# Two-layer decoder trunk: gated linear attention, softmax attention and SwiGLU feed-forward

A Trainium2 kernel in Tile, and a series of changes to it. Each change is traced through the code, then its result is given.

The kernel runs 256 tokens, as two blocks of 128, through two layers of a mixer (gated linear attention plus softmax attention) and a gated feed-forward network. Weight pieces are loaded by nc.sync into 3 raw slots, split by nc.scalar and nc.vector into a high and a low part in 9 "wh" and 9 "wl" slots, and multiplied on nc.tensor in three matmuls per output. `Pacer` interleaves generators: each yield of the projection loop is one step, at which due tasks are traced and `pump` splits and loads further pieces. `manual_schedule()` keeps every queue in traced order, so what can block is a slot whose last reader stands later in the trace.

## The inputs

The reference program's inputs, by name, type and shape:

~~~text
x: float32 [1, 256, 1024]
mix_pre_norm: float32 [2, 1024]
mix_post_norm: float32 [2, 1024]
ffn_pre_norm: float32 [2, 1024]
ffn_post_norm: float32 [2, 1024]
w_in: float32 [2, 1024, 3088]
gla_w_gate_up: float32 [2, 16, 256]
gla_b_gate: float32 [2, 256]
gla_out_norm: float32 [2, 512]
attn_out_norm: float32 [2, 512]
w_out: float32 [2, 1024, 1024]
w_gate: float32 [2, 1024, 2816]
w_up: float32 [2, 1024, 2816]
w_down: float32 [2, 2816, 1024]
~~~

## The kernel

This version passes the check below.

~~~python
import math
from contextlib import ExitStack
import numpy as np
import concourse.bacc as bacc
import concourse.bass as bass
import concourse.tile as tile
from concourse import mybir
from concourse._compat import with_exitstack
from concourse.bass_utils import run_bass_kernel_spmd
from concourse.masks import make_identity
F32 = mybir.dt.float32
R32 = mybir.dt.float32r
I32 = mybir.dt.int32
AF = mybir.ActivationFunctionType
ALU = mybir.AluOpType
PSUM = bass.MemoryType.PSUM
P = 128
S = 256
D = 1024
L = 2
H = 8
HD = 64
AW = 512
GH = 4
GDK = 64
GDV = 128
RANK = 16
CH = 64
IN_W = 3088
DFF = 2816
ROPE = 16
TAU = 16.0
EPS = 1e-6
NEG = -1e30
LEVELS = (16, 8, 4, 2, 1)
FF_CHUNKS = (512, 512, 512, 512, 384, 384)
AHEAD = 6
LOAD_STEPS = 5
NW = 9
NRAW = 3
NWARM = 6
UNITS0 = [(n, j) for n in ("gqk", "aq", "ak", "gr", "gv", "av") for j in range(2)]
UNITS1 = [("gqk", 0), ("aq", 0), ("gqk", 1), ("aq", 1)] + UNITS0[4:]
DELAY = {
    "pre_tp": 1, "post_var": 2, "post_add": 1,
    "gla_tp": 1, "gla_z": 2, "gla_ls": 2, "gla_dve": 1, "gla_gram": 1,
    "go_mm": 1, "go_sq": 1, "go_var": 2, "go_r": 1, "go_tp": 1,
    "gate1": 2, "gate2": 1, "gate3": 1,
    "rope": 1, "rope_tp": 2, "score0": 1, "score_sm": 1, "prob_tp": 3, "group": 2,
    "ao_mm": 1, "ao_n": 1, "ao_sq": 1, "ao_var": 1, "ao_r": 1, "ao_tp": 1,
    "hid_tp": 2, "hid_tp_late": 17,
}
class Pacer:
    def __init__(self):
        self.now = 0
        self.tasks = []
        self.pumps = []
    def spawn(self, gen, delay=0):
        if delay > 0:
            self.tasks.append([self.now + delay, len(self.tasks), gen])
        else:
            self._advance(gen)
    def _advance(self, gen):
        for d in gen:
            if d > 0:
                self.tasks.append([self.now + d, len(self.tasks), gen])
                return
    def step(self):
        self.now += 1
        due = [t for t in self.tasks if t[0] <= self.now]
        self.tasks = [t for t in self.tasks if t[0] > self.now]
        for t in sorted(due, key=lambda t: (t[0], t[1])):
            self._advance(t[2])
        for p in self.pumps:
            p()
@with_exitstack
def trunk(ctx: ExitStack, tc: tile.TileContext, io: dict):
    nc = tc.nc
    const = ctx.enter_context(tc.tile_pool(name="const", bufs=1))
    wpool = ctx.enter_context(tc.tile_pool(name="wpool", bufs=NW))
    sb = ctx.enter_context(tc.tile_pool(name="sb", bufs=2))
    ps = ctx.enter_context(tc.tile_pool(name="ps", bufs=2, space=PSUM))
    ctx.enter_context(tc.manual_schedule())
    pace = Pacer()
    def bank(tag, name):
        return ps.tile([P, 512], F32, tag=tag, bufs={"mm": 2, "tp": 2, "ac": 4}[tag], name=name)
    def t2(name):
        return sb.tile([P, 512], F32, tag="t2", bufs=5, name=name)
    def small(name, n=1):
        return sb.tile([P, n], F32, tag="small", bufs=20, name=name)
    queue = []
    def add(key, srcs, rows, n):
        step = max(1, 1056 // n)
        for k0 in range(0, rows, step):
            queue.append((key, k0, min(step, rows - k0), n, srcs))
    for l in range(L):
        w_in, w_out = io["w_in"][l], io["w_out"][l]
        add((l, "gqk"), [w_in[:, 1536:2048], w_in[:, 3072:3088]], 8, 528)
        for name, c0 in (("aq", 0), ("ak", 512), ("gr", 2560), ("gv", 2048), ("av", 1024)):
            add((l, name), [w_in[:, c0:c0 + 512]], 8, 512)
        add((l, "wo_g"), [w_out[512:1024, :]], 4, 1024)
        add((l, "wo_a"), [w_out[0:512, :]], 4, 1024)
        f0 = 0
        for c, fw in enumerate(FF_CHUNKS):
            add((l, "gate", c), [io["w_gate"][l][:, f0:f0 + fw]], 8, fw)
            add((l, "up", c), [io["w_up"][l][:, f0:f0 + fw]], 8, fw)
            if c:
                add((l, "down", c - 1), [io["w_down"][l][f0 - FF_CHUNKS[c - 1]:f0, :]],
                    FF_CHUNKS[c - 1] // P, 1024)
            f0 += fw
        last = len(FF_CHUNKS) - 1
        add((l, "down", last), [io["w_down"][l][f0 - FF_CHUNKS[last]:f0, :]],
            FF_CHUNKS[last] // P, 1024)
    where = {}
    for i, q in enumerate(queue):
        where.setdefault(q[0], []).append(i)
    raws, parts, issued = [], [], []
    uses = [0] * len(queue)
    freed = [None] * len(queue)
    front = [0]
    def load_next():
        key, k0, kk, n, srcs = queue[len(raws)]
        raw = wpool.tile([P, kk, n], F32, tag="raw", bufs=NRAW, name="raw")
        c0 = 0
        for src in srcs:
            w = src.shape[1]
            nc.sync.dma_start(raw[:, :, c0:c0 + w],
                              src[k0 * P:(k0 + kk) * P, :].rearrange("(k p) n -> p k n", p=P))
            c0 += w
        raws.append(raw)
        issued.append(pace.now)
    def split_next():
        key, k0, kk, n, srcs = queue[len(parts)]
        raw = raws[len(parts)]
        hi = wpool.tile([P, kk, n], R32, tag="wh", name="wh")
        lo = wpool.tile([P, kk, n], R32, tag="wl", name="wl")
        nc.scalar.activation(hi, raw, AF.Copy)
        nc.vector.tensor_tensor(lo, raw, hi.bitcast(F32), op=ALU.subtract)
        parts.append((hi, lo))
    def can_split():
        i = len(parts)
        if i >= len(queue) or i >= len(raws):
            return False
        if pace.now - issued[i] < LOAD_STEPS:
            return False
        return i < NW or (freed[i - NW] is not None and freed[i - NW] < pace.now)
    def pump():
        if can_split() and len(parts) <= front[0] + AHEAD:
            split_next()
        while len(raws) < len(queue) and len(raws) < len(parts) + NRAW:
            load_next()
    def need(i):
        front[0] = max(front[0], i)
        while len(parts) <= i:
            if len(raws) <= i:
                load_next()
            split_next()
        return parts[i]
    def project(key, xt, outs, first=True, last=True, col_outer=False):
        idx = where[key]
        steps = []
        for i in idx:
            _, k0, kk, n, _ = queue[i]
            for k in range(kk):
                for o in range(len(outs)):
                    steps.append((o if col_outer else 0, i, k0, k, o))
        if col_outer:
            steps.sort()
        nk = sum(queue[i][2] for i in idx)
        cols, c = [], 0
        for o in outs:
            cols.append(slice(c, c + o.shape[-1]))
            c += o.shape[-1]
        left = {i: queue[i][2] * len(outs) for i in idx}
        for _, i, k0, k, o in steps:
            hi, lo = need(i)
            xh, xl = xt[k0 + k]
            w_h, w_l = hi[:, k, cols[o]], lo[:, k, cols[o]]
            f = first and k0 + k == 0
            e = last and k0 + k == nk - 1
            nc.tensor.matmul(outs[o], xh, w_h, start=f, stop=False)
            nc.tensor.matmul(outs[o], xh, w_l, start=False, stop=False)
            nc.tensor.matmul(outs[o], xl, w_h, start=False, stop=e)
            left[i] -= 1
            if left[i] == 0:
                uses[i] += 1
                if uses[i] == 2:
                    freed[i] = pace.now
            if outs[o].shape[-1] > 300 or o % 2:
                yield
    def gain(src, n, tag, bufs, eng=None):
        t = sb.tile([P, n], F32, tag=tag, bufs=bufs, name=tag)
        (eng or nc.sync).dma_start(t, bass.AP(tensor=src.tensor, offset=src.offset,
                                              ap=[[0, P], [1, n]]))
        return t
    gains = []
    for l in range(L):
        gains += [io["mix_pre_norm"][l], io["mix_post_norm"][l],
                  io["ffn_pre_norm"][l], io["ffn_post_norm"][l]]
    gtiles = {}
    def load_gain(i):
        if i < len(gains):
            gtiles[i] = gain(gains[i], D, "gain", 2)
    def rstd_of(parts_, n):
        v = small("var", n)
        if len(parts_) == 1:
            nc.vector.tensor_scalar(v, parts_[0], EPS, None, op0=ALU.add)
        else:
            nc.vector.scalar_tensor_tensor(v, parts_[0], EPS, parts_[1], op0=ALU.add, op1=ALU.add)
        r = small("rstd", n)
        nc.gpsimd.tensor_tensor(r, v, nhalf[:, :n], op=ALU.pow)
        return r
    def transpose_pe(src, t0, m, name):
        tp = bank("tp", f"tp_{name}")
        for i in range(m):
            nc.tensor.transpose(tp[:, i * P:(i + 1) * P],
                                src[:, (t0 + i) * P:(t0 + i + 1) * P], ident)
        return tp.rearrange("p (k t) -> p k t", t=P)[:, :m, :]
    def split_x(tv, m, j, name):
        hi = sb.tile([P, 4, P], R32, tag=f"xt{j}", bufs=6, name=f"xh_{name}")
        lo = sb.tile([P, 4, P], R32, tag=f"xt{j}", bufs=6, name=f"xl_{name}")
        nc.scalar.activation(hi[:, :m, :], tv, AF.Copy)
        nc.vector.tensor_tensor(lo[:, :m, :], tv, hi[:, :m, :].bitcast(F32), op=ALU.subtract)
        return [(hi[:, i, :], lo[:, i, :]) for i in range(m)]
    def pre_norm(j, gi, out):
        g = gtiles[gi]
        hx = sb.tile([P, D], F32, tag="wide", bufs=2, name="hx")
        xt = []
        tvs = []
        for i in range(2):
            c = slice(i * 512, (i + 1) * 512)
            nc.vector.tensor_tensor(hx[:, c], h[j][:, c], g[:, c], op=ALU.mult)
        for i in range(2):
            yield DELAY["pre_tp"] if i == 0 else 0
            tvs.append(transpose_pe(hx, 4 * i, 4, "x"))
            xt += split_x(tvs[i], 4, j, "x")
        if j == 1 and gi:
            load_gain(gi + 2)
        ms = small("ms")
        nc.scalar.activation(hx, h[j], AF.Square, scale=1.0 / 32.0, accum_out=ms)
        out[j] = (xt, rstd_of([ms], 1))
    def post_norm(j, banks, gi, then):
        g = gtiles[gi]
        ms, ts = [], []
        for i in range(2):
            t = t2("pn")
            junk = t2("sq")
            m = small("msh")
            nc.scalar.activation(junk, banks[i], AF.Square, scale=1.0 / 32.0, accum_out=m)
            nc.vector.tensor_tensor(t, banks[i], g[:, i * 512:(i + 1) * 512], op=ALU.mult)
            ms.append(m)
            ts.append(t)
        yield DELAY["post_var"]
        r = rstd_of(ms, 1)
        yield DELAY["post_add"]
        for i in range(2):
            c = slice(i * 512, (i + 1) * 512)
            nc.vector.scalar_tensor_tensor(h[j][:, c], ts[i], r, h[j][:, c],
                                           op0=ALU.mult, op1=ALU.add)
            if then is None:
                nc.sync.dma_start(io["out"][0, j * P:(j + 1) * P, c], h[j][:, c])
        if j == 1:
            load_gain(gi + 2)
        if then is not None:
            yield from then
    def mixer(l, xin, xout):
        gi = 4 * l
        st = [dict() for _ in range(2)]
        mixed = [[None] * 8 for _ in range(2)]
        gup = sb.tile([RANK + 1, 256], F32, tag="gup", bufs=1, name="gup")
        g_attn = g_gla = None
        def row_gains():
            nonlocal g_gla
            nc.sync.dma_start(gup[0:RANK, :], io["gla_w_gate_up"][l])
            nc.sync.dma_start(gup[RANK:RANK + 1, :], io["gla_b_gate"][l:l + 1, :])
            g_gla = gain(io["gla_out_norm"][l], AW, "ghead", 1)
        def attn_gain():
            nonlocal g_attn
            g_attn = gain(io["attn_out_norm"][l], AW, "ghead", 1)
        def copy_out(src, j, t):
            nc.scalar.activation(t, src, AF.Copy, scale=xin[j][1])
            return t
        def rows(hd):
            return slice((hd % 2) * GDK, (hd % 2 + 1) * GDK)
        def col(hd, t0):
            return (hd // 2) * P + t0
        def gla(j, qk):
            s = st[j]
            qks = sb.tile([P, 529], F32, tag="qks", bufs=1, name="qks")
            nc.gpsimd.memset(qks[:, 528:529], 1.0)
            for i in range(2):
                copy_out(qk[i][:, :264], j, qks[:, i * 264:(i + 1) * 264])
            yield DELAY["gla_tp"]
            ltp = bank("tp", "ltp")
            nc.tensor.transpose(ltp[0:RANK + 1, 0:P], qks[:, 512:529], ident)
            lowt = sb.tile([RANK + 1, P], F32, tag="lowt", bufs=2, name="lowt")
            nc.vector.tensor_copy(lowt, ltp[0:RANK + 1, 0:P])
            tp = bank("tp", "tp_gqk")
            for i, c in enumerate((2, 3, 0, 1)):
                nc.tensor.transpose(tp[:, i * P:(i + 1) * P], qks[:, c * P:(c + 1) * P], ident)
            kq = sb.tile([P, 512], F32, tag="kq", bufs=2, name="kq")
            nc.vector.tensor_copy(kq[:, 0:256], tp[:, 0:256])
            nc.scalar.activation(kq[:, 256:512], tp[:, 256:512], AF.Copy, scale=GDK ** -0.5)
            yield DELAY["gla_z"]
            zb = bank("tp", "z")
            for p in range(2):
                nc.tensor.matmul(zb[:, p * P:(p + 1) * P], gup[:, p * P:(p + 1) * P], lowt,
                                 start=True, stop=True)
            z = zb[:, 0:256]
            e = sb.tile([P, 256], F32, tag="lsig", bufs=1, name="lsig")
            nc.scalar.activation(e, z, AF.Abs)
            nc.scalar.activation(e, e, AF.Exp, scale=-1.0)
            nc.scalar.activation(e, e, AF.Ln, bias=1.0)
            yield DELAY["gla_ls"]
            nc.vector.scalar_tensor_tensor(e, z, 0.0, e, op0=ALU.min, op1=ALU.subtract)
            b = sb.tile([P, 256], F32, tag="decay", bufs=1, name="decay")
            nc.vector.tensor_tensor_scan(b, scanm, e, 0.0, op0=ALU.mult, op1=ALU.add)
            b3 = b.rearrange("p (a t) -> p a t", t=P)
            exs = [sb.tile([P, 4, 256], F32, tag="wide", bufs=2, name=f"ex{i}") for i in range(2)]
            def ex(i):
                return exs[i // 4][:, i % 4, :]
            order = (32,) + LEVELS
            for i, ll in enumerate(order):
                bv = b.rearrange("p (n w l) -> p n w l", w=2, l=ll)
                ev = ex(i).rearrange("p (n w l) -> p n w l", w=2, l=ll)
                n = 256 // (2 * ll)
                ref = bv[:, :, 0, ll - 1:ll].to_broadcast([P, n, ll])
                nc.vector.tensor_tensor(ev[:, :, 0, :], ref, bv[:, :, 0, :], op=ALU.subtract)
                nc.vector.tensor_tensor(ev[:, :, 1, :], bv[:, :, 1, :], ref, op=ALU.subtract)
                if i % 2:
                    yield DELAY["gla_dve"]
                if i == 3:
                    nc.scalar.activation(exs[0], exs[0], AF.Exp, scale=1.0 / TAU)
            e64 = ex(6).rearrange("p (a t) -> p a t", t=P)
            bl0 = b3[:, :, CH - 1:CH]
            bl1 = b3[:, :, P - 1:P]
            nc.vector.tensor_tensor(e64[:, :, 0:CH], bl0.to_broadcast([P, 2, CH]),
                                    b3[:, :, 0:CH], op=ALU.subtract)
            nc.vector.tensor_copy(e64[:, :, CH:P], b3[:, :, CH:P])
            xa = ex(7).rearrange("p (a t) -> p a t", t=P)
            if j == 0:
                nc.vector.tensor_tensor(xa[:, :, 0:CH], e64[:, :, 0:CH],
                                        bl1.to_broadcast([P, 2, CH]), op=ALU.add)
                nc.vector.tensor_tensor(xa[:, :, CH:P], bl1.to_broadcast([P, 2, CH]),
                                        b3[:, :, CH:P], op=ALU.subtract)
            else:
                nc.vector.tensor_copy(xa[:, :, 0:CH], b3[:, :, 0:CH])
                nc.vector.tensor_tensor(xa[:, :, CH:P], b3[:, :, CH:P],
                                        bl0.to_broadcast([P, 2, CH]), op=ALU.add)
            nc.scalar.activation(exs[1], exs[1], AF.Exp, scale=1.0 / TAU)
            yield DELAY["gla_dve"]
            for i, ll in enumerate(order + (64,)):
                n = 256 // (2 * ll)
                mixv = bass.AP(tensor=kq.tensor, offset=kq.offset,
                               ap=[kq.ap[0], [2 * ll, n], [256 + ll, 2], [1, ll]])
                ev = ex(i).rearrange("p (n w l) -> p n w l", w=2, l=ll)
                nc.vector.tensor_tensor(ev, ev, mixv, op=ALU.mult)
                if i % 2:
                    yield DELAY["gla_dve"]
            half = kq[:, 0:256] if j == 0 else kq[:, 256:512]
            cross = sb.tile([P, 256], F32, tag=f"cross{j}", bufs=1, name=f"cross{j}")
            nc.vector.tensor_tensor(cross, half, ex(7), op=ALU.mult)
            s["cross"] = cross
            yield DELAY["gla_gram"]
            nlev = len(LEVELS) + 1
            fine = [bank("ac", f"fine{r}") for r in range(2)]
            for i in range(nlev):
                for hd in range(GH):
                    r = rows(hd)
                    o0 = i * 64 + (hd // 2) * 32
                    for g in range(4):
                        cc = col(hd, 32 * g)
                        if i < len(LEVELS):
                            lt = ex(1 + i)[r, cc:cc + 32]
                            rt = lt
                        else:
                            lt = kq[r, cc:cc + 32]
                            rt = kq[r, 256 + cc:256 + cc + 32]
                        nc.tensor.matmul(fine[hd % 2][32 * g:32 * g + 32, o0:o0 + 32],
                                         lt, rt, start=True, stop=True)
            coarse = [bank("ac", f"coarse{r}") for r in range(2)]
            for hd in range(GH):
                r = rows(hd)
                cc = col(hd, 0)
                dst = coarse[hd % 2]
                p = hd // 2
                nc.tensor.matmul(dst[0:64, p * 64:(p + 1) * 64], ex(6)[r, cc:cc + 64],
                                 ex(6)[r, cc + 64:cc + 128], start=True, stop=True)
                for g in range(2):
                    nc.tensor.matmul(dst[64 * g:64 * g + 32, 128 + p * 32:160 + p * 32],
                                     ex(0)[r, cc + 64 * g:cc + 64 * g + 32],
                                     ex(0)[r, cc + 64 * g + 32:cc + 64 * g + 64],
                                     start=True, stop=True)
                if j == 1:
                    nc.tensor.matmul(dst[:, 256 + p * P:256 + (p + 1) * P],
                                     st[0]["cross"][r, cc:cc + P], cross[r, cc:cc + P],
                                     start=True, stop=True)
            pt = gla_pt[j].rearrange("p (b a) t -> p a b t", a=2)
            dg = sb.tile([P, 2, 2, 32], F32, tag="dg", bufs=1, name="dg")
            nc.gpsimd.memset(dg, 0.0)
            if j == 1:
                s["pab"] = sb.tile([P, GH, P], F32, tag="pab", bufs=1, name="pab")
                pab = s["pab"].rearrange("p (b a) t -> p a b t", a=2)
            for r in range(2):
                for i in range(nlev):
                    nc.vector.copy_predicated(
                        dg[:, r, :, :], gmask[:, i:i + 1, :].to_broadcast([P, 2, 32]),
                        fine[r][:, i * 64:(i + 1) * 64].rearrange("p (b t) -> p b t", t=32))
                yield DELAY["gla_dve"]
                nc.scalar.activation(pt[0:64, r, :, 64:128],
                                     coarse[r][0:64, 0:128].rearrange("p (b t) -> p b t", t=64),
                                     AF.Copy)
                for g in range(2):
                    q = slice(64 * g, 64 * g + 32)
                    nc.scalar.activation(
                        pt[q, r, :, 64 * g + 32:64 * g + 64],
                        coarse[r][q, 128:192].rearrange("p (b t) -> p b t", t=32), AF.Copy)
                if j == 1:
                    nc.scalar.activation(
                        pab[:, r, :, :],
                        coarse[r][:, 256:512].rearrange("p (b t) -> p b t", t=P), AF.Copy)
            yield DELAY["gla_dve"]
            for g in range(4):
                q = slice(32 * g, 32 * g + 32)
                nc.scalar.activation(pt[q, :, :, q], dg[q, :, :, :], AF.Copy)
        def gla_out(j, gv):
            s = st[j]
            t = sb.tile([P, 512], F32, tag="gv", bufs=2, name="gv")
            s["gv"] = copy_out(gv, j, t)
            yield DELAY["go_mm"]
            ob = bank("ac", "gla_o")
            for hd in range(GH):
                c = slice(hd * GDV, (hd + 1) * GDV)
                if j == 1:
                    nc.tensor.matmul(ob[:, c], s["pab"][:, hd, :], st[0]["gv"][:, c],
                                     start=True, stop=False)
                nc.tensor.matmul(ob[:, c], gla_pt[j][:, hd, :], s["gv"][:, c],
                                 start=(j == 0), stop=True)
            yield DELAY["go_sq"]
            sq = t2("gsq")
            ms = small("gms", GH)
            for hd in range(GH):
                c = slice(hd * GDV, (hd + 1) * GDV)
                nc.scalar.activation(sq[:, c], ob[:, c], AF.Square, scale=GDV ** -0.5,
                                     accum_out=ms[:, hd:hd + 1])
            on = t2("gon")
            nc.vector.tensor_tensor(on, ob, s["gate"], op=ALU.mult)
            yield DELAY["go_var"]
            r = rstd_of([ms], GH)
            yield DELAY["go_r"]
            nc.vector.tensor_tensor(on.rearrange("p (a t) -> p a t", t=GDV),
                                    on.rearrange("p (a t) -> p a t", t=GDV),
                                    r[:, :, None].to_broadcast([P, GH, GDV]), op=ALU.mult)
            yield DELAY["go_tp"]
            mixed[j][4:8] = split_x(transpose_pe(on, 0, 4, "g"), 4, j, "g")
        def gate_of(j, gr):
            x = copy_out(gr, j, t2("grs"))
            e = sb.tile([P, 512], F32, tag="gate", bufs=2, name="gate")
            st[j]["gate"] = e
            nc.scalar.activation(e, x, AF.Abs)
            nc.scalar.activation(e, e, AF.Exp, scale=-1.0)
            nc.scalar.activation(e, e, AF.Ln, bias=1.0)
            yield DELAY["gate1"]
            nc.vector.scalar_tensor_tensor(e, x, 0.0, e, op0=ALU.min, op1=ALU.subtract)
            nc.vector.tensor_tensor(x, x, g_gla, op=ALU.mult)
            if j == 1:
                attn_gain()
            yield DELAY["gate2"]
            nc.scalar.activation(e, e, AF.Exp)
            yield DELAY["gate3"]
            nc.vector.tensor_tensor(e, e, x, op=ALU.mult)
        kt = sb.tile([P, 4, 2 * P], F32, tag="kt", bufs=1, name="kt")
        def roped_t(j, src, dst):
            t = copy_out(src, j, t2("qk_sb"))
            v = t.rearrange("p (a d) -> p a d", d=HD)
            cs = rope[:, j, 0:1, :].to_broadcast([P, H, ROPE])
            sn0 = rope[:, j, 1:2, 0:8].to_broadcast([P, H, 8])
            sn1 = rope[:, j, 1:2, 8:16].to_broadcast([P, H, 8])
            a = sb.tile([P, H, ROPE], F32, tag="ra", bufs=1, name="ra")
            c = sb.tile([P, H, ROPE], F32, tag="rc", bufs=1, name="rc")
            yield DELAY["rope"]
            nc.vector.tensor_tensor(a, v[:, :, 0:ROPE], cs, op=ALU.mult)
            nc.vector.tensor_tensor(c[:, :, 0:8], v[:, :, 8:16], sn0, op=ALU.mult)
            nc.vector.tensor_tensor(c[:, :, 8:16], v[:, :, 0:8], sn1, op=ALU.mult)
            nc.vector.tensor_tensor(v[:, :, 0:ROPE], a, c, op=ALU.add)
            yield DELAY["rope_tp"]
            tv = transpose_pe(t, 0, 4, "heads")
            nc.scalar.activation(dst, tv, AF.Copy)
        def attn_q(j, src):
            qt = sb.tile([P, 4, P], F32, tag="qt", bufs=2, name="qt")
            st[j]["qt"] = qt
            yield from roped_t(j, src, qt)
        def attn_k(j, src):
            s = st[j]
            yield from roped_t(j, src, kt[:, :, j * P:(j + 1) * P])
            yield DELAY["score0"]
            nk = P * (j + 1)
            per = 512 // nk
            lc = logc[:, 0, :] if j == 0 else logc[:, 1:3, :].rearrange("p a t -> p (a t)")
            nm = small("nmax", H)
            rs = small("rsum", H)
            s["rs"] = rs
            s["pts"] = {}
            groups = [[q + r for q in range(0, H, 2)][i:i + per]
                      for i in range(0, H // 2, per) for r in range(2)]
            def one_group(gi, heads):
                sc = bank("ac", "score")
                for i, hd in enumerate(heads):
                    r = slice((hd % 2) * HD, (hd % 2 + 1) * HD)
                    nc.tensor.matmul(sc[:, i * nk:(i + 1) * nk], s["qt"][r, hd // 2, :],
                                     kt[r, hd // 2, 0:nk], start=True, stop=True)
                pr = sb.tile([P, 512], F32, tag="prob", bufs=2, name="prob")
                yield DELAY["score_sm"]
                for i, hd in enumerate(heads):
                    c = slice(i * nk, (i + 1) * nk)
                    one = slice(hd, hd + 1)
                    nc.vector.tensor_tensor_reduce(pr[:, c], sc[:, c], lc, -HD ** -0.5, -4.0 * NEG,
                                                   ALU.add, ALU.min, nm[:, one])
                    nc.scalar.activation(pr[:, c], pr[:, c], AF.Exp, bias=nm[:, one], scale=-1.0,
                                         accum_out=rs[:, one])
                yield DELAY["prob_tp"]
                tp = bank("tp", "tp_prob")
                for i in range(4):
                    nc.tensor.transpose(tp[:, i * P:(i + 1) * P], pr[:, i * P:(i + 1) * P], ident)
                pt = sb.tile([P, 512], F32, tag="ptile", bufs=6, name="ptile")
                if gi % 2:
                    nc.vector.tensor_copy(pt, tp)
                else:
                    nc.scalar.activation(pt, tp, AF.Copy)
                for i, hd in enumerate(heads):
                    s["pts"][hd] = (pt, i * (j + 1))
            for gi, heads in enumerate(groups):
                pace.spawn(one_group(gi, heads))
                yield DELAY["group"]
        def attn_v(j, src):
            s = st[j]
            t = sb.tile([P, 512], F32, tag="av", bufs=2, name="av")
            s["av"] = copy_out(src, j, t)
            yield DELAY["ao_mm"]
            ob = bank("ac", "att_o")
            nb = j + 1
            for hd in range(H):
                pt, i = s["pts"][hd]
                c = slice(hd * HD, (hd + 1) * HD)
                for m in range(nb):
                    nc.tensor.matmul(ob[:, c], pt[:, (i + m) * P:(i + m + 1) * P],
                                     st[m]["av"][:, c], start=(m == 0), stop=(m == nb - 1))
            ri = small("rinv", H)
            nc.vector.reciprocal(ri, s["rs"])
            yield DELAY["ao_n"]
            on = t2("aon")
            nc.vector.tensor_tensor(on.rearrange("p (a t) -> p a t", t=HD),
                                    ob.rearrange("p (a t) -> p a t", t=HD),
                                    ri[:, :, None].to_broadcast([P, H, HD]), op=ALU.mult)
            yield DELAY["ao_sq"]
            sq = t2("asq")
            ms = small("ams")
            nc.scalar.activation(sq, on, AF.Square, scale=AW ** -0.5, accum_out=ms)
            yield DELAY["ao_var"]
            r = rstd_of([ms], 1)
            yield DELAY["ao_r"]
            nc.vector.scalar_tensor_tensor(on, on, r, g_attn, op0=ALU.mult, op1=ALU.mult)
            yield DELAY["ao_tp"]
            mixed[j][0:4] = split_x(transpose_pe(on, 0, 4, "a"), 4, j, "a")
        task = {"gqk": gla, "aq": attn_q, "ak": attn_k, "gr": gate_of, "gv": gla_out, "av": attn_v}
        def unit(name, j):
            while xin[j] is None:
                yield
            if name == "gqk":
                outs = [bank("mm", "gqk0"), bank("ac", "gqk1")]
                yield from project((l, name), xin[j][0], [o[:, :264] for o in outs])
                pace.spawn(gla(j, outs))
            else:
                pb = bank("mm", name)
                yield from project((l, name), xin[j][0], [pb])
                pace.spawn(task[name](j, pb))
        nc.scalar.preload_act_table_set("natural_log_exp_and_others")
        order = UNITS0 if l == 0 else UNITS1
        for n, (name, j) in enumerate(order):
            if n == 1:
                row_gains()
            yield from unit(name, j)
        for j in range(2):
            bk = [bank("ac", f"wo{i}") for i in range(2)]
            for part, lo in (("wo_g", 4), ("wo_a", 0)):
                while mixed[j][lo] is None:
                    yield
                yield from project((l, part), mixed[j][lo:lo + 4], bk, first=(lo == 4),
                                   last=(lo == 0))
            pace.spawn(post_norm(j, bk, gi + 1, pre_norm(j, gi + 2, xout)))
    def ffn(l, xin, xout):
        gi = 4 * l + 3
        nch = len(FF_CHUNKS)
        acc = [None, None]
        hid = {}
        nc.scalar.preload_act_table(AF.Silu)
        sgs = {}
        def gate(c, j):
            while xin[j] is None:
                yield
            fw = FF_CHUNKS[c]
            gb = bank("mm", "gate_ps")
            yield from project((l, "gate", c), xin[j][0], [gb[:, :fw]])
            sgs[j] = t2("sg")
            nc.scalar.activation(sgs[j][:, :fw], gb[:, :fw], AF.Silu, scale=xin[j][1])
        def up(c, j):
            fw = FF_CHUNKS[c]
            ub = bank("mm", "up_ps")
            yield from project((l, "up", c), xin[j][0], [ub[:, :fw]])
            pace.spawn(hidden(c, j, ub[:, :fw], sgs[j]))
        def hidden(c, j, ub, sg):
            m = FF_CHUNKS[c] // P
            nc.vector.scalar_tensor_tensor(sg[:, :m * P], ub, xin[j][1], sg[:, :m * P],
                                           op0=ALU.mult, op1=ALU.mult)
            yield DELAY["hid_tp"] if c in (0, nch - 1) else DELAY["hid_tp_late"]
            hid[c, j] = split_x(transpose_pe(sg, 0, m, "h"), m, j, "h")
        def down(c, j):
            if acc[j] is None:
                acc[j] = [bank("ac", f"dn{j}{i}") for i in range(2)]
            while (c, j) not in hid:
                yield
            yield from project((l, "down", c), hid[c, j], acc[j], first=(c == 0),
                               last=(c == nch - 1), col_outer=(c == nch - 1))
        for c in range(nch):
            if c == 0:
                seq = [(gate, 0), (up, 0), (gate, 1), (up, 1)]
            else:
                seq = [(gate, 0), (gate, 1), (up, 0), (up, 1)]
            for part, j in seq:
                yield from part(c, j)
            if 0 < c < nch - 1:
                for j in range(2):
                    yield from down(c - 1, j)
        for j in range(2):
            yield from down(nch - 2, j)
            yield from down(nch - 1, j)
            then = pre_norm(j, gi + 1, xout) if l + 1 < L else None
            pace.spawn(post_norm(j, acc[j], gi, then))
    warm = t2("warm")
    nc.vector.memset(warm, 0.0)
    nhalf = const.tile([P, 4], F32, name="nhalf")
    ident = const.tile([P, P], F32, name="ident")
    make_identity(nc, ident)
    nc.gpsimd.memset(nhalf, -0.5)
    h = [const.tile([P, D], F32, name=f"h{j}") for j in range(2)]
    for i in range(2):
        c = slice(i * 512, (i + 1) * 512)
        nc.sync.dma_start(h[0][:, c], io["x"][0, 0:P, c])
    gtiles[0] = gain(gains[0], D, "gain", 2)
    load_next()
    nc.sync.dma_start(h[1], io["x"][0, P:2 * P, :])
    load_next()
    load_next()
    logc = const.tile([P, 3, P], F32, name="logc")
    rope = const.tile([P, 2, 2, ROPE], F32, name="rope")
    scanm = const.tile([P, 2 * P], F32, name="scanm")
    gmask = const.tile([P, len(LEVELS) + 1, 32], I32, name="gmask")
    gla_pt = []
    for j in range(2):
        t = const.tile([P, GH, P], F32, name=f"gla_pt{j}")
        nc.gpsimd.memset(t, 0.0)
        gla_pt.append(t)
    wps = bank("ac", "warm")
    for _ in range(NWARM):
        nc.tensor.matmul(wps, warm[:, :P], warm, start=True, stop=True)
    xt = [None, None]
    pace.pumps.append(pump)
    pace.spawn(pre_norm(0, 0, xt))
    pace.step()
    for _ in range(2):
        split_next()
        load_next()
    pace.spawn(pre_norm(1, 0, xt))
    def consts():
        for t, name in ((rope, "rope"), (scanm, "scanm"), (logc, "logc"), (gmask, "gmask")):
            nc.sync.dma_start(t, io[name])
        yield 8
        load_gain(1)
        load_gain(2)
    pace.spawn(consts(), 4)
    def main():
        x = xt
        for l in range(L):
            xf = [None, None]
            yield from mixer(l, x, xf)
            x = [None, None]
            yield from ffn(l, xf, x)
    for _ in main():
        pace.step()
    while pace.tasks:
        pace.step()
def tables():
    t = np.arange(S)
    dist = t[:, None] - t[None, :]
    mult = ((dist >= 0) & (dist <= 128)).astype(np.float64)
    mult += (dist >= 0) & (dist % 4 == 0) & (dist <= 512)
    mult += (dist >= 0) & (dist % 16 == 0) & (dist <= 2048)
    lc = np.where(mult > 0, 8.0 * np.log(np.maximum(mult, 1.0)), NEG).astype(np.float32)
    logc = np.stack([lc[:P, :P], lc[P:, :P], lc[P:, P:]], axis=1)
    half = ROPE // 2
    inv = np.float32(500000.0) ** (-(np.arange(half, dtype=np.float32) * np.float32(2.0))
                                   / np.float32(ROPE))
    ang = t.astype(np.float32)[:, None] * inv.astype(np.float32)[None, :]
    cos, sin = np.cos(ang), np.sin(ang)
    rope = np.stack([np.concatenate([cos, cos], 1), np.concatenate([-sin, sin], 1)], axis=1)
    rope = rope.reshape(2, P, 2, ROPE).transpose(1, 0, 2, 3).astype(np.float32)
    scanm = np.ones((P, 2 * P), np.float32)
    scanm[:, ::CH] = 0.0
    s = np.arange(32)[:, None]
    u = np.arange(32)[None, :]
    ms = [(s // (2 * ll) == u // (2 * ll)) & (s % (2 * ll) < ll) & (u % (2 * ll) >= ll)
          for ll in LEVELS] + [s == u]
    gmask = np.tile(np.stack(ms, axis=1), (4, 1, 1)).astype(np.int32)
    return {"logc": logc, "rope": rope, "scanm": scanm, "gmask": gmask}
def kernel(**inputs):
    arrays = {k: np.ascontiguousarray(np.asarray(v)) for k, v in inputs.items()}
    arrays.update({k: np.ascontiguousarray(v) for k, v in tables().items()})
    nc = bacc.Bacc("TRN2", target_bir_lowering=False, num_devices=1)
    io = {}
    for k, v in arrays.items():
        io[k] = nc.dram_tensor(k, v.shape, mybir.dt.from_np(v.dtype), kind="ExternalInput").ap()
    io["out"] = nc.dram_tensor("out_0_dram", arrays["x"].shape, F32, kind="ExternalOutput").ap()
    with tile.TileContext(nc) as tc:
        trunk(tc, io)
    if not nc.is_finalized():
        nc.finalize()
    r = run_bass_kernel_spmd(nc, [arrays], core_ids=[0])
    return r.results[0]["out_0_dram"]
~~~

## The check

Each version is built for the chip and then run in the instruction-level simulator with its race detector on. The run must end, and the outputs must be finite and agree with the reference within bounds. A version can fail by a data race (a PSUM bank conflict among them), a semaphore race, a deadlock, NaN or inf, wrong values, a read of memory that it has not written, or a refusal by the build. The simulator fills memory that was never written with NaN and refuses most reads of bytes that still belong to an earlier tile. Tile gives a tile its slot at its first write; tiles of one tag take their slots in the order in which the code first writes them, while other ready work may be reordered; a deadlock over slots is found when the kernel is built.

## Change 1, to the kernel above

~~~diff
--- before.py
+++ after.py
@@ -35,10 +35,9 @@
 LEVELS = (16, 8, 4, 2, 1)
 FF_CHUNKS = (512, 512, 512, 512, 384, 384)
 AHEAD = 6
-LOAD_STEPS = 5
 NW = 9
 NRAW = 3
-NWARM = 6
+NWARM = 14
 UNITS0 = [(n, j) for n in ("gqk", "aq", "ak", "gr", "gv", "av") for j in range(2)]
 UNITS1 = [("gqk", 0), ("aq", 0), ("gqk", 1), ("aq", 1)] + UNITS0[4:]
 DELAY = {
@@ -48,7 +47,7 @@
     "gate1": 2, "gate2": 1, "gate3": 1,
     "rope": 1, "rope_tp": 2, "score0": 1, "score_sm": 1, "prob_tp": 3, "group": 2,
     "ao_mm": 1, "ao_n": 1, "ao_sq": 1, "ao_var": 1, "ao_r": 1, "ao_tp": 1,
-    "hid_tp": 2, "hid_tp_late": 17,
+    "hid_tp": 2, "hid_tp_late": 9,
 }
 class Pacer:
     def __init__(self):
@@ -114,7 +113,7 @@
     where = {}
     for i, q in enumerate(queue):
         where.setdefault(q[0], []).append(i)
-    raws, parts, issued = [], [], []
+    raws, parts = [], []
     uses = [0] * len(queue)
     freed = [None] * len(queue)
     front = [0]
@@ -128,7 +127,6 @@
                               src[k0 * P:(k0 + kk) * P, :].rearrange("(k p) n -> p k n", p=P))
             c0 += w
         raws.append(raw)
-        issued.append(pace.now)
     def split_next():
         key, k0, kk, n, srcs = queue[len(parts)]
         raw = raws[len(parts)]
@@ -140,8 +138,6 @@
     def can_split():
         i = len(parts)
         if i >= len(queue) or i >= len(raws):
-            return False
-        if pace.now - issued[i] < LOAD_STEPS:
             return False
         return i < NW or (freed[i - NW] is not None and freed[i - NW] < pace.now)
     def pump():
@@ -234,7 +230,7 @@
             yield DELAY["pre_tp"] if i == 0 else 0
             tvs.append(transpose_pe(hx, 4 * i, 4, "x"))
             xt += split_x(tvs[i], 4, j, "x")
-        if j == 1 and gi:
+        if j == 1:
             load_gain(gi + 2)
         ms = small("ms")
         nc.scalar.activation(hx, h[j], AF.Square, scale=1.0 / 32.0, accum_out=ms)
@@ -594,26 +590,24 @@
         acc = [None, None]
         hid = {}
         nc.scalar.preload_act_table(AF.Silu)
-        sgs = {}
-        def gate(c, j):
+        def gate_up(c, j, wait):
             while xin[j] is None:
                 yield
             fw = FF_CHUNKS[c]
+            xt, r = xin[j]
             gb = bank("mm", "gate_ps")
-            yield from project((l, "gate", c), xin[j][0], [gb[:, :fw]])
-            sgs[j] = t2("sg")
-            nc.scalar.activation(sgs[j][:, :fw], gb[:, :fw], AF.Silu, scale=xin[j][1])
-        def up(c, j):
-            fw = FF_CHUNKS[c]
+            yield from project((l, "gate", c), xt, [gb[:, :fw]])
+            sg = t2("sg")
+            nc.scalar.activation(sg[:, :fw], gb[:, :fw], AF.Silu, scale=r)
             ub = bank("mm", "up_ps")
-            yield from project((l, "up", c), xin[j][0], [ub[:, :fw]])
-            pace.spawn(hidden(c, j, ub[:, :fw], sgs[j]))
-        def hidden(c, j, ub, sg):
-            m = FF_CHUNKS[c] // P
-            nc.vector.scalar_tensor_tensor(sg[:, :m * P], ub, xin[j][1], sg[:, :m * P],
-                                           op0=ALU.mult, op1=ALU.mult)
-            yield DELAY["hid_tp"] if c in (0, nch - 1) else DELAY["hid_tp_late"]
-            hid[c, j] = split_x(transpose_pe(sg, 0, m, "h"), m, j, "h")
+            yield from project((l, "up", c), xt, [ub[:, :fw]])
+            def finish():
+                nc.vector.scalar_tensor_tensor(sg[:, :fw], ub[:, :fw], r, sg[:, :fw],
+                                               op0=ALU.mult, op1=ALU.mult)
+                yield wait
+                m = fw // P
+                hid[c, j] = split_x(transpose_pe(sg, 0, m, "h"), m, j, "h")
+            pace.spawn(finish())
         def down(c, j):
             if acc[j] is None:
                 acc[j] = [bank("ac", f"dn{j}{i}") for i in range(2)]
@@ -622,14 +616,10 @@
             yield from project((l, "down", c), hid[c, j], acc[j], first=(c == 0),
                                last=(c == nch - 1), col_outer=(c == nch - 1))
         for c in range(nch):
-            if c == 0:
-                seq = [(gate, 0), (up, 0), (gate, 1), (up, 1)]
-            else:
-                seq = [(gate, 0), (gate, 1), (up, 0), (up, 1)]
-            for part, j in seq:
-                yield from part(c, j)
-            if 0 < c < nch - 1:
-                for j in range(2):
+            for j in range(2):
+                wait = DELAY["hid_tp"] if c in (0, nch - 1) else DELAY["hid_tp_late"]
+                yield from gate_up(c, j, wait)
+                if 0 < c < nch - 1:
                     yield from down(c - 1, j)
         for j in range(2):
             yield from down(nch - 2, j)
@@ -646,10 +636,9 @@
     for i in range(2):
         c = slice(i * 512, (i + 1) * 512)
         nc.sync.dma_start(h[0][:, c], io["x"][0, 0:P, c])
-    gtiles[0] = gain(gains[0], D, "gain", 2)
+    gtiles[0] = gain(gains[0], D, "gain", 2, nc.scalar)
     load_next()
     nc.sync.dma_start(h[1], io["x"][0, P:2 * P, :])
-    load_next()
     load_next()
     logc = const.tile([P, 3, P], F32, name="logc")
     rope = const.tile([P, 2, 2, ROPE], F32, name="rope")
@@ -665,18 +654,13 @@
         nc.tensor.matmul(wps, warm[:, :P], warm, start=True, stop=True)
     xt = [None, None]
     pace.pumps.append(pump)
-    pace.spawn(pre_norm(0, 0, xt))
-    pace.step()
-    for _ in range(2):
-        split_next()
-        load_next()
-    pace.spawn(pre_norm(1, 0, xt))
+    for j in range(2):
+        pace.spawn(pre_norm(j, 0, xt))
     def consts():
         for t, name in ((rope, "rope"), (scanm, "scanm"), (logc, "logc"), (gmask, "gmask")):
             nc.sync.dma_start(t, io[name])
         yield 8
         load_gain(1)
-        load_gain(2)
     pace.spawn(consts(), 4)
     def main():
         x = xt
~~~

The change drops the LOAD_STEPS gate, reworks start-up loads and the gain load order, raises NWARM, and fuses gate and up into gate_up with down(c - 1, j) following each j and hid_tp_late at 9. Two things are to be checked: whether each hidden split_x finds "xt{j}" slots whose readers precede it, and whether every "gain" load finds a slot freed without a wait cycle.

Tag `xt{j}` has 6 slots: `xin[j]` keeps 4 and one `hid` pair 2. In chunks 1 to 4 `finish` splits 9 steps after the up projection, and `down(c - 1, j)` takes 8, so the readers of `hid[c - 1, j]` come first. In chunk 5 `gate_up` is the last reader of `xin[j]`, which opens 4 slots. Gains load as 0, 2, 1, 3 on two slots, each after the multiplies of the gain it replaces. Both places hold.

The weights decide. Gate 1, up 1 and down 0 are 4 pieces each, `wh` has 9 slots, and a piece is released only after its use for j = 1. At c = 1 `gate_up(1, 0)` uses 8 pieces and the first piece of down 0 takes the ninth slot. For the next, `can_split` refuses, but `need` calls `split_next()` without that test.

`nc.scalar.activation(hi, raw, AF.Copy)` waits for a `wh` slot; the slot waits for matmuls of `gate_up(1, 1)`; these stand on nc.tensor behind `down(0, 0)`, which waits for that activation. Three raw tiles stay held, so the next load waits too.

Verdict: it deadlocks.

Result: the version deadlocked.

~~~text
DeadlockException: Deadlock detected!
Tile wh_1916 (needed by I-1918, InstActivation from kernel.py::135) is waiting for a slot of tag 'wh' (without tag= or offset=, a tile's tag is its name) of pool 'wpool' (bufs=9); all of that tag's slots are held by wh_1693, wh_1752, wh_1764, wh_1776, wh_1788, wh_1803, wh_1832, wh_1853, wh_1865.
Tile raw_1923 (needed by I-1924, InstDMACopy from kernel.py::126) is waiting for a slot of tag 'raw' (without tag= or offset=, a tile's tag is its name) of pool 'wpool' (bufs=3); all of that tag's slots are held by raw_1836, raw_1857, raw_1869.
If the tiles on a line above must be live at the same time, raise bufs= for their tag or give some of them another tag.
  line 707, in kernel: with tile.TileContext(nc) as tc:
~~~

## Change 2, to the kernel above

~~~diff
--- before.py
+++ after.py
@@ -128,7 +128,6 @@
                               src[k0 * P:(k0 + kk) * P, :].rearrange("(k p) n -> p k n", p=P))
             c0 += w
         raws.append(raw)
-        issued.append(pace.now)
     def split_next():
         key, k0, kk, n, srcs = queue[len(parts)]
         raw = raws[len(parts)]
@@ -140,8 +139,6 @@
     def can_split():
         i = len(parts)
         if i >= len(queue) or i >= len(raws):
-            return False
-        if pace.now - issued[i] < LOAD_STEPS:
             return False
         return i < NW or (freed[i - NW] is not None and freed[i - NW] < pace.now)
     def pump():
@@ -234,7 +231,7 @@
             yield DELAY["pre_tp"] if i == 0 else 0
             tvs.append(transpose_pe(hx, 4 * i, 4, "x"))
             xt += split_x(tvs[i], 4, j, "x")
-        if j == 1 and gi:
+        if j == 1:
             load_gain(gi + 2)
         ms = small("ms")
         nc.scalar.activation(hx, h[j], AF.Square, scale=1.0 / 32.0, accum_out=ms)
@@ -646,10 +643,9 @@
     for i in range(2):
         c = slice(i * 512, (i + 1) * 512)
         nc.sync.dma_start(h[0][:, c], io["x"][0, 0:P, c])
-    gtiles[0] = gain(gains[0], D, "gain", 2)
+    gtiles[0] = gain(gains[0], D, "gain", 2, nc.scalar)
     load_next()
     nc.sync.dma_start(h[1], io["x"][0, P:2 * P, :])
-    load_next()
     load_next()
     logc = const.tile([P, 3, P], F32, name="logc")
     rope = const.tile([P, 2, 2, ROPE], F32, name="rope")
@@ -676,7 +672,6 @@
             nc.sync.dma_start(t, io[name])
         yield 8
         load_gain(1)
-        load_gain(2)
     pace.spawn(consts(), 4)
     def main():
         x = xt
~~~

The change removes the LOAD_STEPS test, issues the first gain load from nc.scalar, drops one early load_next(), and moves the load of gain 2 from consts into the first pre_norm for j == 1. Two things are to be checked: whether the "gain" slots can serve loads in the order 0, 2, 1, 3, and whether each raw load follows the split that releases its slot.

Tag "gain" has 2 slots. Gain 0 is read by four multiplies into `hx`, all traced when the two `pre_norm` generators are spawned. `load_gain(2)` is traced at step 2 and takes the unused slot. `consts` starts at step 5 and reaches `load_gain(1)` at step 13; it needs only gain 0's four earlier multiplies. Gain 3 is loaded in `post_norm` for j == 1, three steps after the last multiply that reads gain 1, while gain 2 keeps its slot. Every gain load waits only for earlier work.

Two raws are loaded early. In `pace.step()` the pump now splits piece 0 at once and loads raws 2 and 3. The start-up loop then splits 1, loads 4, splits 2, loads 5. Each load r follows split r - 3, whose activation and subtract are the only readers of that slot.

Later `len(raws) < len(parts) + NRAW` keeps the same distance. Pieces are needed in queue order, so `need(i)` loads at most piece i itself. `issued` stays empty and is read nowhere.

Verdict: it passes the check.

Result: the version passed the check.

## Change 3, to the kernel above

~~~diff
--- before.py
+++ after.py
@@ -665,12 +665,8 @@
         nc.tensor.matmul(wps, warm[:, :P], warm, start=True, stop=True)
     xt = [None, None]
     pace.pumps.append(pump)
-    pace.spawn(pre_norm(0, 0, xt))
-    pace.step()
-    for _ in range(2):
-        split_next()
-        load_next()
-    pace.spawn(pre_norm(1, 0, xt))
+    for j in range(2):
+        pace.spawn(pre_norm(j, 0, xt))
     def consts():
         for t, name in ((rope, "rope"), (scanm, "scanm"), (logc, "logc"), (gmask, "gmask")):
             nc.sync.dma_start(t, io[name])
~~~

The change spawns both initial pre_norm generators together and removes the pace.step() and the two split_next()/load_next() pairs between them. Two things are to be checked: whether need and pump still keep raw loads and splits in an order that the NRAW slots allow, and whether both pre_norm runs fit the "wide" and "tp" slots without a wait cycle.

Three raws are loaded before the generators start. `unit` finds `xin[0]` None and yields once; in step 1 both `pre_norm` generators finish, and `pump` neither splits, since 1 is below `LOAD_STEPS`, nor loads, since 3 raws equal 0 parts plus `NRAW`. `need(0)` then splits piece 0, and step 2 loads raw 3. `need(1)` splits piece 1 and step 4 loads raw 4; step 5 splits piece 2 and loads raw 5. Every load r follows split r - 3, so the removed pairs are replaced in the same slot order.

The two `hx` tiles fill the two "wide" slots; the next tiles of the tag are `exs` of `gla`, written after both `Square` activations are traced. The four "tp" fills use 2 slots, and each fill is read by the `split_x` traced right after it, so the third follows the first one's readers. `xt{j}` gives 4 of 6.

On nc.tensor the transposes for j = 1 stand before the first projection. They need `h[1]`, whose load is ahead of raws 1 and 2 on nc.sync and waits for no slot.

Verdict: it passes the check.

Result: the version passed the check.

## Change 4, on top of change 2

~~~diff
--- before.py
+++ after.py
@@ -35,10 +35,9 @@
 LEVELS = (16, 8, 4, 2, 1)
 FF_CHUNKS = (512, 512, 512, 512, 384, 384)
 AHEAD = 6
-LOAD_STEPS = 5
 NW = 9
 NRAW = 3
-NWARM = 6
+NWARM = 14
 UNITS0 = [(n, j) for n in ("gqk", "aq", "ak", "gr", "gv", "av") for j in range(2)]
 UNITS1 = [("gqk", 0), ("aq", 0), ("gqk", 1), ("aq", 1)] + UNITS0[4:]
 DELAY = {
@@ -114,7 +113,7 @@
     where = {}
     for i, q in enumerate(queue):
         where.setdefault(q[0], []).append(i)
-    raws, parts, issued = [], [], []
+    raws, parts = [], []
     uses = [0] * len(queue)
     freed = [None] * len(queue)
     front = [0]
@@ -661,12 +660,8 @@
         nc.tensor.matmul(wps, warm[:, :P], warm, start=True, stop=True)
     xt = [None, None]
     pace.pumps.append(pump)
-    pace.spawn(pre_norm(0, 0, xt))
-    pace.step()
-    for _ in range(2):
-        split_next()
-        load_next()
-    pace.spawn(pre_norm(1, 0, xt))
+    for j in range(2):
+        pace.spawn(pre_norm(j, 0, xt))
     def consts():
         for t, name in ((rope, "rope"), (scanm, "scanm"), (logc, "logc"), (gmask, "gmask")):
             nc.sync.dma_start(t, io[name])
~~~

The change raises NWARM to 14, deletes the unused LOAD_STEPS and issued, and spawns both initial pre_norm generators together without the step, splits and loads between them. Two things are to be checked: whether load_gain(2), now traced before any weight split, gets a "gain" slot without blocking nc.sync, and whether the first project calls find their raw tiles loaded and split in slot order.

Both `pre_norm` generators trace their multiplies at step 0 and the rest in step 1, so `load_gain(2)` is traced before `pump` splits anything. Gain 0 holds one "gain" slot and the other has never been written, so the load starts without a release. Ahead of it on nc.sync are `h[0]`, raw 0, `h[1]` and raw 1, which wait for no slot either. `load_gain(1)` comes at step 12 and needs gain 0's four multiplies, traced at step 0.

In step 1 the pump splits piece 0 and then loads raws 2 and 3; raw 2 is the third of `NRAW` slots and raw 3 follows split 0. Steps 2, 3 and 4 each split one piece, while a piece of `gqk` lasts two steps, so pieces 0 to 3 are split before `need` asks for them. The first 9 pieces take fresh "wh" and "wl" slots.

The 14 warm-up matmuls all write `wps` with `start=True`, read the zeroed `warm`, and no instruction reads `wps`. The deleted names have no reader left.

Verdict: it passes the check.

Result: the version passed the check.

## Change 5, to the kernel above

~~~diff
--- before.py
+++ after.py
@@ -140,8 +140,6 @@
     def can_split():
         i = len(parts)
         if i >= len(queue) or i >= len(raws):
-            return False
-        if pace.now - issued[i] < LOAD_STEPS:
             return False
         return i < NW or (freed[i - NW] is not None and freed[i - NW] < pace.now)
     def pump():
~~~

The change removes the test in can_split that holds a split back until LOAD_STEPS steps after its raw load was issued. Two things are to be checked: whether no split on nc.scalar or nc.vector waits for a raw load queued on nc.sync behind work needing a later instruction of those engines, and whether each "wh" and "wl" slot's last matmul is traced before its reuse.

`can_split` refuses while `i >= len(raws)` and `need` loads a missing raw first, so a split of piece r is always traced after its load. That load needs split r - 3, by `len(raws) < len(parts) + NRAW`. Between raw loads nc.sync also carries `h[1]` and the tables, which wait for no slot; gains, whose slots are released by multiplies traced before the load; `gup`, whose layer 0 readers are the `zb` matmuls; and the single "ghead" slot, which `attn_gain()` refills after the j == 1 product with `g_gla` and `row_gains()` in layer 1 after layer 0's `attn_v`; after the last raw load come the output stores, each traced after its add. Every wait on nc.sync points back in the trace, so a split that now comes sooner after its load waits longer but closes no circle.

`can_split` still demands `freed[i - NW] < pace.now`, and `freed` is set only when the second use is traced. `need` skips that test. The widest run of pieces between first and second use is 8: gate and up of chunk 0, `gqk` and `aq` in `UNITS1`, or `wo_g` and `wo_a`. The last two downs make 6. With 9 slots, piece i - 9 has both uses traced whenever `need(i)` splits.

Verdict: it passes the check.

Result: the version passed the check.

## Change 6, on top of change 4

~~~diff
--- before.py
+++ after.py
@@ -47,7 +47,7 @@
     "gate1": 2, "gate2": 1, "gate3": 1,
     "rope": 1, "rope_tp": 2, "score0": 1, "score_sm": 1, "prob_tp": 3, "group": 2,
     "ao_mm": 1, "ao_n": 1, "ao_sq": 1, "ao_var": 1, "ao_r": 1, "ao_tp": 1,
-    "hid_tp": 2, "hid_tp_late": 17,
+    "hid_tp": 2, "hid_tp_late": 9,
 }
 class Pacer:
     def __init__(self):
~~~

The change lowers hid_tp_late from 17 to 9 steps, so the transposes and split_x of the middle chunks are traced earlier. Two things are to be checked: whether the split for hid[c, j] gets "xt{j}" slots given where down(c - 1, j) reads hid[c - 1, j], and whether the weight splits those down matmuls need stand ahead of that split on nc.scalar and nc.vector.

For chunks 1 to 4 `xin[j]` holds 4 of the 6 `xt{j}` slots and `hid[c - 1, j]` the other 2. `hidden(c, 0)` is spawned after `up(c, 0)`; `up(c, 1)` takes 8 steps, so at step 9 its split is traced after the first of the 8 triples of `down(c - 1, 0)`. `hidden(c, 1)` likewise falls after the first triple of `down(c - 1, 1)`. Its `hi` activation on nc.scalar therefore waits for seven triples that nc.tensor runs after the transposes.

Call the first gate piece G. Gate is G to G + 3, up G + 4 to G + 7, down G + 8 to G + 11. Down pieces need `freed` for G - 1 to G + 2, all set by the end of `gate(c, 1)`. In `up(c, 0)` the front reaches G + 7, so `AHEAD` admits all four, and the pump splits them before `up(c, 1)` starts.

Both parts of every down weight thus stand ahead of the blocked activation and subtract. The seven triples need nothing else from nc.scalar or nc.vector, finish, and release the two slots.

Verdict: it passes the check.

Result: the version passed the check.
